# A change to a kernel

A Trainium2 kernel in raw Bass. Each change is traced through the code before it is run; then its result is given, and at the end why.

## The inputs

From the reference program:

~~~python
D_MODEL = 1024
BATCH = 1
SEQ = 512
DEPTH = 2
DEEPNORM_ALPHA = (2 * DEPTH) ** 0.25
DEEPNORM_BETA = (8 * DEPTH) ** -0.25
LN_EPS = 1e-5
ROPE_THETA = 500000.0
ROPE_FRACTION = 4
RWKV_HEAD_DIM = 64
RWKV_DIM = D_MODEL // 2
RWKV_HEADS = RWKV_DIM // RWKV_HEAD_DIM
DECAY_LORA = max(32, int(round(1.8 * D_MODEL ** 0.5 / 32)) * 32)
ICLR_LORA = max(32, int(round(1.8 * D_MODEL ** 0.5 / 32)) * 32)
GATE_LORA = max(32, int(round(0.6 * D_MODEL ** 0.8 / 32)) * 32)
RWKV_GN_EPS = 64e-5
RWKV_PROJ_COLS = 3 * RWKV_DIM + DECAY_LORA + ICLR_LORA + GATE_LORA
MOBA_HEAD_DIM = 128
MOBA_WIDTH = D_MODEL - RWKV_DIM
MOBA_HEADS = MOBA_WIDTH // MOBA_HEAD_DIM
MOBA_BLOCK = 256
MOBA_TOPK = 3
MOBA_Q_CHUNK = 16
AB_IN_COLS = RWKV_PROJ_COLS + 3 * MOBA_WIDTH
AB_OUT_COLS = RWKV_DIM + MOBA_WIDTH
DIL_PAIRS = ((128, 1), (512, 4), (2048, 16))
DIL_GROUPS = len(DIL_PAIRS)
DIL_HEAD_DIM = 128
DIL_HEADS = D_MODEL // DIL_HEAD_DIM
C_WIDTH = DIL_HEADS * DIL_HEAD_DIM
def setup_inputs(seed=0):
    out = dict(first_inputs(seed))
    for name, value in second_inputs(seed + 1).items():
        if name != "x":
            out[name + "_2"] = value
    return out
def setup_inputs(seed=0):
    import zlib
    import numpy as np
    out = dict(_drawn_inputs(seed))
    spreads = {}
    factors = {'ab_w_up': 8.0,
     'ab_a0': 6.435,
     'ab_k_k': 156.455,
     'ab_k_a': 8.0,
     'ab_lnx_g': 8.0,
     'ab_lnx_b': 8.0,
     's5_lambda_re_2': 200.0,
     'mix_gain_2': 3.59,
     'ln_mix_post_2': 3.131,
     'ln_ffn_pre_2': 3.376,
     'ln_ffn_post_2': 48.163,
     's5_lambda_im_2': 24.221,
     's5_b_re_2': 33.704,
     's5_b_im_2': 34.184,
     's5_c_re_2': 34.68,
     's5_c_im_2': 33.864,
     's5_log_dt_2': 24.345}
    for name, (base, spread) in spreads.items():
        noise = np.random.default_rng([zlib.crc32(name.encode()), seed]).standard_normal(out[name].shape)
        drawn = base * np.exp(spread * noise) if base else spread * noise
        out[name] = jnp.asarray(drawn.astype(out[name].dtype))
    for name, factor in factors.items():
        out[name] = (out[name] * factor).astype(out[name].dtype)
    return out
~~~

## The kernel

This version passes the check below. Parts that the changes do not touch are left out, as marked.

~~~python
from collections import namedtuple
from contextlib import ExitStack
import numpy as np
import concourse.bass as bass
from concourse import mybir
F32 = mybir.dt.float32
F32R = mybir.dt.float32r
BF16 = mybir.dt.bfloat16
ALU = mybir.AluOpType
ACT = mybir.ActivationFunctionType
AX = mybir.AxisListType
P = 128
# ... lines 13 to 20 left out
C = 64
NCH = T // C
# ... lines 23 to 35 left out
    at, out = 0, {}
# ... lines 37 to 77 left out
    both = lambda m: np.concatenate([m, m], 0)
# ... lines 79 to 98 left out
class Core:
    def __init__(self, nc, io, ctx):
# ... lines 101 to 113 left out
        at, size = at_of("W"), KT * P * 4
# ... lines 115 to 119 left out
        self.banks = ctx.enter_context(nc.psum_tensor("banks", [P, 8, T], F32))
        self.psum = [self.banks[:, i, :] for i in range(8)]
# ... lines 122 to 161 left out
    def __init__(self, core, name, at=None, end=None):
        core.stage += 1
        self.core, self.nc, self.tag = core, core.nc, f"{name}{core.stage}_"
        self.ctx = ExitStack()
        self.own, self.cleared = [], []
        self.at, self.end = at_of("S") if at is None else at, end_of("W") if end is None else end
# ... lines 168 to 178 left out
        at, self.at = self.at, self.at + (n + 31) // 32 * 32
        assert self.at <= self.end, (self.tag, name, self.at - self.end)
        return self.nc.alloc_sbuf_tensor_at(self.tag + name, shape, dt, offset=at)
    def placed(self, name, shape, at, dt=F32):
# ... lines 183 to 189 left out
        self.cleared, self.core.to_clear = self.core.to_clear, []
# ... lines 191 to 207 left out
def inv_root(act, out, src, sem, bias=0.0, scale=1.0):
    done(act, act.activation(out, src, ACT.Ln, bias=bias, scale=scale), sem)
# ... lines 210 to 220 left out
class Plain(Evac):
    def __init__(self, Z, off=0):
        self.Z, self.off = Z, off
    def act(self, act, core, b, i):
        act.activation(self.Z[:, b + self.off, :], core.bank(i), ACT.Copy).then_inc(core.freed(i), 1)
# ... lines 226 to 247 left out
    def __init__(self, hh, hl, n, before=None):
        self.hh, self.hl, self.before = hh, hl, before
# ... lines 250 to 272 left out
class Gated(Evac):
    pair = 2
    def __init__(self, hh, hl, rms, before=None):
        self.hh, self.hl, self.rms, self.before = hh, hl, rms, before
# ... lines 277 to 281 left out
    def act(self, act, core, b, i):
# ... lines 283 to 289 left out
        act.activation(self.hh[:, m, :], self.prod[:], ACT.Copy).then_inc(self.s.hidden_hi, 1)
# ... lines 291 to 311 left out
class Shift(Evac):
    def __init__(self, Z, at, order, params_in, tiles):
        self.Z, self.at, self.order, self.params_in, self.tiles = Z, at, order, params_in, tiles
# ... lines 315 to 319 left out
    def act(self, act, core, b, i):
# ... lines 321 to 324 left out
        act.activation(self.tmp[b % 2][:, 1:T + 1], core.bank(i), ACT.Copy).then_inc(core.freed(i), 1)
# ... lines 326 to 340 left out
class MobaTiles(Evac):
    def __init__(self, Z, at):
        self.Z, self.at = Z, at
# ... lines 344 to 346 left out
    def act(self, act, core, b, i):
        h, r = divmod(b, 3)
        act.activation(self.Z[:, 15 + 4 * r + h, :], core.bank(i), ACT.Copy, scale=1.0 if r else P ** -0.5).then_inc(core.freed(i), 1)
# ... lines 350 to 366 left out
class Moba:
    FROM = 3
    def __init__(self, core, st, Z, O, tiles, cast):
        self.core, self.Z, self.O, self.tiles, self.cast = core, Z, O, tiles, cast
# ... lines 371 to 379 left out
        core, s = self.core, self.s
# ... lines 381 to 390 left out
        core, s = self.core, self.s
# ... lines 392 to 399 left out
    def turn(self, pe, i, h, qb):
        core, s = self.core, self.s
# ... lines 402 to 408 left out
        core, s = self.core, self.s
# ... lines 410 to 417 left out
    def pe(self, pe, j):
        if self.item(j - 1):
            self.turn(pe, *self.item(j - 1))
# ... lines 421 to 428 left out
    def act(self, act, j):
        core, s = self.core, self.s
        if self.item(j - 2) and self.item(j - 2)[2] == NT - 1:
            i, h, qb = self.item(j - 2)
            act.wait_ge(s.mixed, i + 1)
            act.activation(self.O[:, 4 + h, :], core.psum[6], ACT.Copy).then_inc(s.mixed_out, 1)
        if self.item(j - 1):
# ... lines 436 to 440 left out
            act.activation(self.probt[:, 0:n], core.psum[4][:, 0:n], ACT.Copy).then_inc(s.turned_out, 1)
        if self.item(j):
            i, h, qb = self.item(j)
            if qb == 0:
# ... lines 445 to 447 left out
                act.activation(self.vtok[h % 2], core.psum[5].rearrange("p (b k) -> p b k", k=P), ACT.Copy).then_inc(s.vtok_out, 1)
# ... lines 449 to 454 left out
        core, s = self.core, self.s
# ... lines 456 to 464 left out
class RwkvInputs:
    def __init__(self, core, st, Z, small, norm, gate, AR, elast, shift, moba):
        self.core, self.Z, self.shift, self.moba, self.norm = core, Z, shift, moba, norm[:]
# ... lines 468 to 483 left out
        core, s = self.core, self.s
# ... lines 485 to 522 left out
    def act(self, act, j):
        core, s, Z = self.core, self.s, self.Z
# ... lines 525 to 552 left out
        if j == 26:
# ... lines 554 to 558 left out
            for c in range(4):
                act.wait_ge(s.gate_in, c + 1)
                act.activation(self.gate[:, c, :], core.bank(self.moba.b0 + 23 + c), ACT.Copy).then_inc(s.gate_out, 1)
    def dve(self, dve, j):
        core, s, k, a, kk = self.core, self.s, self.k, self.a, self.kk
# ... lines 564 to 584 left out
        if j == 23:
            dve.wait_ge(s.kk_sum, 4)
            dve.tensor_scalar(self.norm, core.banks[:, 3:7, :], 1e-24, None, ALU.max).then_inc(s.clamped, 1)
# ... lines 588 to 618 left out
        self.core = core
# ... lines 620 to 633 left out
        core = self.core
# ... lines 635 to 637 left out
        core = self.core
# ... lines 639 to 648 left out
class LayerNorm:
    shifts = True
    def __init__(self, core, st, tag, gain, bias, parts, rms=False, spill=None):
        self.core, self.gain, self.bias, self.spill = core, gain, bias, spill
# ... lines 653 to 664 left out
    def mean_of(self, k, cols):
# ... lines 666 to 669 left out
        return self.core.banks[:, SHIFT_BANK:MEAN_BANK + 1, HALVES[0]]
# ... lines 671 to 673 left out
        core = self.core
# ... lines 675 to 682 left out
        core = self.core
# ... lines 684 to 687 left out
        core = self.core
# ... lines 689 to 711 left out
        core, s, Y = self.core, self.s, self.core.Y
# ... lines 713 to 726 left out
        core, s = self.core, self.s
# ... lines 728 to 735 left out
        core, s, Y, line = self.core, self.s, self.core.Y, self.core.line
# ... lines 737 to 746 left out
        core, s, line = self.core, self.s, self.core.line
# ... lines 748 to 795 left out
        core, s, Y, line = self.core, self.s, self.core.Y, self.core.line
# ... lines 797 to 859 left out
class RmsPost:
    shifts = False
    def __init__(self, core, st, tag, post, parts=None, pre=None, restored=None):
        self.core, self.post, self.pre, self.restored = core, post, pre, restored
# ... lines 864 to 875 left out
        core = self.core
# ... lines 877 to 893 left out
        core, s = self.core, self.s
# ... lines 895 to 901 left out
        core, s, line = self.core, self.s, self.core.line
# ... lines 903 to 907 left out
    def act_last(self, act, evac, whole):
        core, s, line = self.core, self.s, self.core.line
        def square(h):
            i, cols = self.b0 + KD - 1 + h, HALVES[h]
            if isinstance(evac, Plain):
                act.activation(core.Y[:, KD - 1, cols], core.bank(i)[:, cols], ACT.Copy).then_inc(core.freed(i), 1)
# ... lines 914 to 919 left out
        def high(i):
            k, cols = self.items[i]
            act.wait_ge(s.x, i + 1)
            act.activation(self.xh[:, k, cols], core.X[:, k, cols], ACT.Copy, scale=core.param(self.pre, k)).then_inc(self.src_hi, 1)
# ... lines 924 to 942 left out
        core, s, X, Y, line = self.core, self.s, self.core.X, self.core.Y, self.core.line
# ... lines 944 to 1003 left out
class Split:
    items = None
    late = None
    def __init__(self, st, src, parts, landed=None):
        self.src, self.landed = src, landed
# ... lines 1009 to 1011 left out
    def high(self, act, k):
        if self.landed:
            act.wait_ge(self.landed[k], 16)
        act.activation(self.xh[:, k, :], self.src[:, k, :], ACT.Copy).then_inc(self.src_hi, 1)
# ... lines 1016 to 1024 left out
class Begun:
# ... lines 1026 to 1028 left out
        self.src, self.begun, self.rest, self.last = src, begun, rest, last
# ... lines 1030 to 1032 left out
    def high(self, act, k):
        act.activation(self.xh[:, k, :], self.src[:, k, :], ACT.Copy).then_inc(self.src_hi, 1)
# ... lines 1035 to 1041 left out
        self.src_lo, self.before = lo, before
# ... lines 1043 to 1047 left out
    def __init__(self, core, st, tag, n_blocks, kts, segments, source, norm=None, beside=(), ring=GEMM_BANKS, ahead=()):
        self.core, self.source, self.norm, self.beside = core, source, norm, beside
# ... lines 1050 to 1070 left out
class Chain:
    def __init__(self, core, st, parts, aside=None, aside_at=8, split_before=False, split_on=False, begun=None, onward=None, entered=False):
        self.core, self.parts, self.aside, self.aside_at = core, parts, aside, aside_at
# ... lines 1074 to 1081 left out
        core = self.core
# ... lines 1083 to 1094 left out
        core, upto = self.core, min(self.splits + RAW, len(self.core.stream))
        for u in range(core.n_loaded, upto):
            self.load(sp, u)
        core.n_loaded = upto
    def high(self, act, u):
        core = self.core
        n = core.stream[u][1] * P
        more = sum(PIECES - 1 for p in core.in_pieces if p % RAW == u % RAW and p <= u)
        act.wait_ge(core.w_landed[u % RAW], 16 * (u // RAW + 1 + more))
        act.activation(core.w_hi[u % SLOTS][:, 0:n], core.raw[u % RAW][:, 0:n], ACT.Copy).then_inc(core.hi_ready, 1)
    def low(self, dve, u):
        core = self.core
# ... lines 1107 to 1110 left out
    def act(self, act):
        core, first = self.core, self.parts[0].source
# ... lines 1113 to 1120 left out
        for part in self.parts:
# ... lines 1122 to 1124 left out
            for j in range(part.n):
                u = part.u0 + j
                if part.norm and j == part.n - 1:
# ... lines 1128 to 1130 left out
                    continue
# ... lines 1132 to 1150 left out
    def dve(self, dve):
        core, first = self.core, self.parts[0].source
# ... lines 1153 to 1164 left out
        for part in self.parts:
# ... lines 1166 to 1169 left out
            for j in range(part.n):
                u = part.u0 + j
                if part.norm and j == part.n - 1:
# ... lines 1173 to 1177 left out
                    continue
# ... lines 1179 to 1207 left out
    def pe(self, pe):
        core = self.core
        if self.begun:
            self.begun.pe(pe)
        for part in self.parts:
# ... lines 1213 to 1217 left out
            for j in range(part.n_outer, part.n):
                u = part.u0 + j
                b, i = divmod(j, part.U)
                if self.entered and u == self.u0:
                    continue
# ... lines 1223 to 1226 left out
                if part.norm and b == KD - 1:
                    self.in_halves(pe, part, j, before)
                    continue
# ... lines 1230 to 1253 left out
        core, (xh, xl) = self.core, self.onward
        u, bank = core.n_units, GEMM_BANKS[core.ring_at]
# ... lines 1256 to 1265 left out
    def in_halves(self, pe, part, j, before):
        core, src, u, i = self.core, part.source, part.u0 + j, j % part.U
        banks = core.bank(part.b0 + KD - 1), core.bank(part.b0 + KD)
        hi, lo = self.slot(u)
        def products(h, k):
            w, kk, cols = slice(k * P, (k + 1) * P), before + k, HALVES[h]
            bank, last = banks[h][:, cols], i == part.U - 1 and k == part.kts[i] - 1
# ... lines 1273 to 1290 left out
    def by_items(self, pe, part):
        core, src = self.core, part.source
        units = range(part.n_outer)
        banks = [core.bank(part.b0 + i) for i in units]
        for n, (k, cols) in enumerate(src.items):
            w, last = slice(k * P, (k + 1) * P), n == len(src.items) - 1
            for i in units:
# ... lines 1298 to 1303 left out
                pe.matmul(banks[i][:, cols], hi[:, w], src.xh[:, k, cols], start=n == 0, stop=False, skip_group_check=True)
                pe.matmul(banks[i][:, cols], lo[:, w], src.xh[:, k, cols], start=False, stop=False, skip_group_check=True)
# ... lines 1306 to 1308 left out
            for i in units:
                hi, lo = self.slot(part.u0 + i)
                mm = pe.matmul(banks[i][:, cols], hi[:, w], src.xl[:, k, cols], start=False, stop=last, skip_group_check=True)
# ... lines 1312 to 1314 left out
        core, part = self.core, self.parts[0]
        src, bank, w = part.source, core.bank(part.b0 + i), slice(k * P, (k + 1) * P)
# ... lines 1317 to 1326 left out
    def rest(self, pe, part):
        core, src = self.core, part.source
        units = range(part.n_outer)
        banks = [core.bank(part.b0 + i) for i in units]
        for k in src.rest:
            n, w = src.order.index(k), slice(k * P, (k + 1) * P)
            pe.wait_ge(src.src_hi, n + 1)
            for i in units:
                hi, lo = self.slot(part.u0 + i)
                pe.matmul(banks[i], hi[:, w], src.xh[:, k, :], start=False, stop=False)
                pe.matmul(banks[i], lo[:, w], src.xh[:, k, :], start=False, stop=False)
            pe.wait_ge(src.src_lo, n + 1)
            for i in units:
                hi, lo = self.slot(part.u0 + i)
                mm = pe.matmul(banks[i], hi[:, w], src.xl[:, k, :], start=False, stop=n == KD - 1)
                if n == KD - 1:
                    mm.then_inc(core.unit_used, 1)
    def outer(self, pe, part):
# ... lines 1345 to 1347 left out
        core, src = self.core, part.source
        units = range(part.n_outer)
        banks = [core.bank(part.b0 + i) for i in units]
        if part.u0 and isinstance(src, Split):
            keep_busy(core, pe, SHIFT_BANK, 3)
        for k in range(KD):
            w = slice(k * P, (k + 1) * P)
            for i in units:
# ... lines 1356 to 1359 left out
                if i == 0:
                    pe.wait_ge(src.src_hi, k + 1)
                pe.matmul(banks[i], hi[:, w], src.xh[:, k, :], start=k == 0, stop=False)
                pe.matmul(banks[i], lo[:, w], src.xh[:, k, :], start=False, stop=False)
            for side, steps in part.ahead:
                if k < len(steps):
                    side.middle(pe, steps[k][0])
            pe.wait_ge(src.src_lo, k + 1)
            for i in units:
                hi, lo = self.slot(part.u0 + i)
                mm = pe.matmul(banks[i], hi[:, w], src.xl[:, k, :], start=False, stop=k == KD - 1)
                if k == KD - 1:
                    mm.then_inc(core.unit_used, 1)
            for side, steps in part.ahead:
                if k < len(steps):
                    side.pe(pe, steps[k][0])
                    for j in steps[k][1:]:
                        side.middle(pe, j)
                        side.pe(pe, j)
    def run(self, st, pool=None, sync_first=None, sync=None, scalar_first=None, scalar_last=None):
        block = st.block(pool)
        @block.sync
        def _(sp):
            if sync_first:
                sync_first(sp)
            self.loads(sp)
            if sync:
                sync(sp)
        @block.scalar
        def _(act):
            if scalar_first:
                scalar_first(act)
            self.act(act)
            if scalar_last:
                scalar_last(act)
        @block.vector
        def _(dve):
            self.dve(dve)
        @block.tensor
        def _(pe):
            self.pe(pe)
DECAY = float(np.exp(-0.5))
Programs = namedtuple("Programs", "act dve pe")
PIECES = 4
def rwkv(core, st, Z, O, gate, AR, elast, chain, mixed):
    nc, Y = core.nc, core.Y
    half = lambda e: slice(64 * e, 64 * e + 64)
    timed = lambda c: half(c % 2)
    tokens = lambda ap: ap.rearrange("p c n t -> p (c n t)").rearrange("p (a n e t) -> p a n e t", a=2, n=NCH, e=2)
    tok_of = lambda ap, c, e, n: tokens(ap)[timed(c), c // 2, n, e]
    heads = [(2 * q + b, q, b, e) for q in range(2) for b in range(2) for e in range(2)]
    chunked = lambda ap: ap.rearrange("p c (n t) -> p c n t", t=C)
    grouped = lambda ap: ap.rearrange("p c t -> p (c t)").rearrange("p (a h e m t) -> p a h e m t", a=2, h=2, e=2, t=C)
    groups = [(a, h) for a in range(2) for h in range(2)]
    of_head = lambda ap, c, e, n: ap[timed(c), c // 2, n // 4, e, n % 4]
    of_chunk = lambda ap, n: ap[:, :, n // 4, :, n % 4, :]
    paired = lambda ap: ap.rearrange("p (q b) t -> p q b t", b=2)
    rows = lambda ap: ap.rearrange("p b m t -> p (b m t)")
    tokB, tokK = (st.placed(n, [P, 4, NCH, C], at_of("S") + (8 + 4 * i) * TILE) for i, n in enumerate(("tokB", "tokK")))
    tokA = st.placed("tokA", [P, 4, NCH, C], LINE_AT(0))
    tokV = chunked(Z[:, 8:12, :])
    Q = st.placed("Q", [P, 2, 2, 4, C], Z1_AT + 13 * TILE)
    states, SAs = Q[:, 0], Q[:, 1]
    squares = st.placed("squares", [P, T], Z1_AT + 12 * TILE)
    inverse, starts, centred = (st.placed(n, shape, at_of("Y") + i * TILE) for n, i, shape in
                                (("inverse", 4, [P, 2, T]), ("starts", 6, [P, 2, 4, C]), ("centred", 7, [P, P])))
    r, k, v = Z[:, 0:4, :], Z[:, 4:8, :], Z[:, 8:12, :]
    lw, a, kk = Z[:, 15:19, :], Z[:, 19:23, :], Z[:, 23:27, :]
    at, rt = AR[:, :, :, 0, :], AR[:, :, :, 1, :]
    bt, kt, bonus = chunked(a), chunked(k), O[:, 0:4, :]
    Nt, X, XT = grouped(kk), grouped(k), grouped(Y[:, 0:4, :])
    Arb, Aak, Ark = grouped(lw), grouped(a), grouped(r)
    s = st.sems("copied bonus_ready preset shifted gated gate_scaled const_ready "
                "tok tok_out pairs masked x_first "
                "q_ready q_out x_prod x_sum x_turned "
                "d_ready d_out xd_ready xd_out a_ready a_out sa_ready sa_out h_ready h_out start_ready states_in y_ready y_out "
                "squared var log inv y_scaled", "rwkv_")
    PAIR_BANKS, TOK_BANKS = (slice(0, 2), slice(2, 4)), (slice(4, 6), slice(6, 8))
    PAIR_BANK, TOK_BANK = ((0, 1), (2, 3)), ((4, 5), (6, 7))
    Q_BANK, X_BANK, D_BANKS, XD_BANKS = (6, 7), (2, 3), (4, 5, 4, 5), (0, 1, 4, 5)
# ... lines 1440 to 1445 stand in the diff
    SPANS = [(0, 1), (2, 3), (4, 5), (6,), (7,)]
    DONE = [2, 4, 6, 7, 8]
    def span_of(flat, i, n=None):
        if len(SPANS[i]) == 1:
            return flat[:, 256 * (i % 2):256 * (i % 2) + 256].rearrange("p (c t) -> p c t", t=C)
        both = flat.rearrange("p (c n t) -> p c n t", n=2, t=C)
        return both if n is None else both[:, :, n % 2]
    def chunks_of(ap, i):
        n = SPANS[i][0]
        return ap[:, :, n] if len(SPANS[i]) == 1 else ap[:, :, n:n + 2]
    two_banks = lambda banks: core.banks[:, banks, 0:2 * C].rearrange("p b (q t) -> p q b t", t=C)
    def lvl(name, i):
        m = core.const(name)[:, i * C:(i + 1) * C]
        return m.rearrange("p (o u t) -> p o u t", o=1, u=1).broadcast_to([P, 2, 4, C])
    in_group = lambda bank: core.psum[bank].rearrange("p (e m t) -> p e m t", e=2, t=C)
    of_bank = lambda e, m: slice((4 * e + m) * C, (4 * e + m + 1) * C)
    in_chunk = [(b, m, e) for e in range(2) for m in range(4) for b in range(2)]
    source, u0 = mixed.source, mixed.u0
    ident = core.const("ident")
    for i in range(RAW):
        chain.paces[u0 + RAW + i] = [(s.q_ready, 3 + PIECES * i + j) for j in range(PIECES)]
        core.in_pieces.append(u0 + RAW + i)
    level0 = core.const("lmask")[:, 0:C].bitcast(mybir.dt.uint32).rearrange("p (o u t) -> p o u t", o=1, u=1).broadcast_to([P, 2, 4, C])
    MASKED = [3, 6, 8, 10, 13, 16, 18, 20]
    def scalar(act):
        for c in range(2):
            act.activation(bonus[:, c, :], core.psum[3 + c], ACT.Copy).then_inc(s.copied, 1)
        for a_, h in groups:
            act.activation(XT[:, a_, h], lvl("lmask", 6), ACT.Copy).then_inc(s.preset, 1)
        for i, (what, c) in enumerate(TOK):
# ... lines 1476 to 1483 stand in the diff
        for c in range(4):
            act.activation(O[:, c, :], O[:, c, :], ACT.Identity, bias=core.param("gnb", c)).then_inc(s.shifted, 1)
            act.wait_ge(s.d_ready, c + 1)
            act.activation(Aak[:, groups[c][0], groups[c][1]], in_group(D_BANKS[c]), ACT.Copy).then_inc(s.d_out, 1)
        for c in range(4):
            act.wait_ge(s.xd_ready, c + 1)
            act.activation(Aak[:, groups[c][0], groups[c][1]], in_group(XD_BANKS[c]), ACT.Copy).then_inc(s.xd_out, 1)
        for k in source.begun:
            source.high(act, k)
        def answer(n):
            act.wait_ge(s.y_ready, n + 1)
            banks = H_BANKS if n == NCH - 1 else Y_BANKS
            act.activation(paired(at[:, :, n]), two_banks(banks), ACT.Copy).then_inc(s.y_out, 1)
        def square(n):
            i = min(n // 2, 3) + (n == 7)
            if i:
                act.wait_ge(s.var, i if i < 4 else 3)
            act.wait_ge(s.y_out, n + 1)
            act.activation(span_of(squares, i, n), at[:, :, n], ACT.Square).then_inc(s.squared, 1)
        def logs(i):
            inv = span_of(inverse[:, i % 2], i)
            act.wait_ge(s.var, i + 1)
            if i > 1:
                act.wait_ge(s.y_scaled, 3 * (i - 2) + 1)
            width = 4 * C * len(SPANS[i])
            src = core.psum[VAR_BANK][:, 0:width]
            src = src.rearrange("p (c t) -> p c t", t=C) if len(SPANS[i]) == 1 else src.rearrange("p (c n t) -> p c n t", n=2, t=C)
            act.activation(inv, src, ACT.Ln, bias=core.param("eps_gn"), scale=1.0 / 64).then_inc(s.log, 1)
            act.wait_ge(s.log, i + 1)
            act.activation(inv, inv, ACT.Exp, scale=-0.5).then_inc(s.inv, 1)
        for n in range(NCH):
            answer(n)
            if n in (2, 4, 6):
                logs(n // 2 - 1)
            square(n)
            for c in {2: (0,), 3: (1, 2, 3)}.get(n, ()):
                act.wait_ge(s.gated, c + 1)
                act.activation(gate[:, c, :], gate[:, c, :], ACT.Copy, scale=core.param("gng", c)).then_inc(s.gate_scaled, 1)
        logs(3)
        logs(4)
        act.wait_ge(s.y_scaled, 3 * len(SPANS))
    def vector(dve):
        dve.tensor_tensor(bonus[:, 2:4], core.banks[:, 5:7, :], v[:, 2:4], ALU.mult).then_inc(s.bonus_ready, 1)
        dve.scalar_tensor_tensor(centred[:], core.const("blk"), -1.0 / 64, ident, ALU.mult, ALU.add).then_inc(s.const_ready, 1)
        def products(p):
            return core.banks[:, PAIR_BANKS[p % 2], :].rearrange("p b (m u) -> p b m u", u=P)
        for a_ in range(2):
            for h in range(2):
                p, g = 4 * a_ + h, 2 * a_ + h
                pairs = products(p)
                dve.wait_ge(s.pairs, p + 1)
                dve.tensor_tensor(Nt[:, a_, h], pairs[:, :, :, 0:C], lvl("rmask", 0), ALU.mult).then_inc(s.masked, 1)
                dve.tensor_tensor(Arb[:, a_, h], pairs[:, :, :, C:P], lvl("rmask", 1), ALU.mult).then_inc(s.masked, 1)
                dve.wait_ge(s.preset, g + 1)
                dve.copy_predicated(XT[:, a_, h], level0, pairs[:, :, :, 0:C]).then_inc(s.masked, 1)
            if not a_:
                dve.wait_ge(s.copied, 2)
                dve.tensor_tensor(bonus[:, 0:2], bonus[:, 0:2], v[:, 0:2], ALU.mult).then_inc(s.bonus_ready, 1)
            dve.wait_ge(s.tok, tok_at("b", a_))
            for h in range(2):
                p = 4 * a_ + 2 + h
                pairs = products(p)
                dve.wait_ge(s.pairs, p + 1)
                dve.tensor_tensor(Aak[:, a_, h], pairs[:, :, :, 0:C], lvl("rmask", 2), ALU.mult).then_inc(s.masked, 1)
                dve.tensor_tensor(Ark[:, a_, h], pairs[:, :, :, C:P], lvl("rmask", 3), ALU.mult).then_inc(s.masked, 1)
            dve.wait_ge(s.tok, tok_at("k", a_))
            dve.wait_ge(s.masked, MASKED[4 * a_ + 1])
            for h in range(2):
                dve.transpose(rows(X[:, a_, h]), rows(XT[:, a_, h])).then_inc(s.x_first, 1)
        for i in range(3):
            chain.low(dve, u0 + i)
        for n in range(1, 22):
            if n <= 20:
                l, c = divmod(n + 3, 4)
                dve.wait_ge(s.q_ready, n)
                if n > 2:
                    dve.wait_ge(s.x_prod, n - 2)
                dve.tensor_tensor(Q[:, c % 2], in_group(Q_BANK[c % 2]), lvl("lmaskt", l), ALU.mult).then_inc(s.q_out, 1)
            if n > 1:
                c = (n - 2) % 4
# ... lines 1564 to 1572 left out
        def question(n):
# ... lines 1574 to 1577 left out
            asked = core.banks[:, pair, 2 * C * i:2 * C * i + 2 * C].rearrange("p b (q t) -> p q b t", t=C)
# ... lines 1579 to 1596 left out
        def finish(i, step):
            y, inv = chunks_of(at, i), span_of(inverse[:, i % 2], i)
            o, g = chunks_of(chunked(O[:, 0:4, :]), i), chunks_of(chunked(gate), i)
            if step == 0:
                dve.wait_ge(s.inv, i + 1)
                dve.tensor_tensor(y, y, inv, ALU.mult).then_inc(s.y_scaled, 1)
            if step == 1:
                dve.wait_ge(s.gate_scaled, 4)
                dve.wait_ge(s.y_scaled, 3 * i + 1)
                dve.tensor_tensor(y, y, g, ALU.mult).then_inc(s.y_scaled, 1)
            if step == 2:
                dve.wait_ge(s.y_scaled, 3 * i + 2)
                dve.tensor_tensor(o, o, y, ALU.add).then_inc(s.y_scaled, 1)
        question(1)
        question(2)
        state(0)
        start(1)
        question(3)
        question(4)
        told(1)
        gated(0)
        state(1)
        start(2)
        source.low(dve, 4)
        source.low(dve, 5)
        told(2)
        question(5)
        question(6)
        source.low(dve, 6)
        state(2)
        start(3)
        gated(1)
        told(3)
        question(7)
        gated(2)
        state(3)
        start(4)
        gated(3)
        told(4)
        source.low(dve, 7)
        finish(0, 0)
        state(4)
        start(5)
        told(5)
        state(5)
        start(6)
        finish(0, 1)
        told(6)
        finish(0, 2)
        finish(1, 0)
        state(6)
        start(7)
        told(7)
        for i, steps in ((1, (1, 2)), (2, (0, 1, 2)), (3, (0, 1, 2)), (4, (0, 1, 2))):
            for step in steps:
                finish(i, step)
    def tensor(pe):
        def pair(p, of, a_, h):
            banks = PAIR_BANK[p % 2]
            if p == 1:
                pe.wait_ge(s.copied, 1)
            if p > 1:
                pe.wait_ge(s.masked, MASKED[p - 2])
            for m in range(4):
                for b in range(2):
                    c, n = 2 * a_ + b, 4 * h + m
                    for e in range(2):
                        mm = pe.matmul(core.psum[banks[e]][timed(c), m * P:(m + 1) * P], of[half(e), c, n],
                                       AR[half(e), c, n].rearrange("p a t -> p (a t)"), start=True, stop=True)
            mm.then_inc(s.pairs, 1)
        def tok(i):
            what, a_ = TOK[i]
            banks, src = TOK_BANK[i % 2], TOK_IN[what]
            if i < 2:
                pe.wait_ge(s.copied, 2)
                pe.wait_ge(s.bonus_ready, 1)
            else:
                pe.wait_ge(s.tok_out, i - 1)
            if what == "v":
                pe.wait_ge(s.const_ready, 1)
            turn = centred[:] if what == "v" else ident
# ... lines 1678 to 1684 stand in the diff
            pe.wait_ge(s.masked, MASKED[4 * a_ + 2 + h])
            pe.wait_ge(s.tok_out, tok_at("v", a_))
            if g > 1:
                pe.wait_ge(s.d_out, g - 1)
            for b, m, e in in_chunk:
                c, n = 2 * a_ + b, 4 * h + m
                mm = pe.matmul(core.psum[D_BANKS[g]][timed(c), of_bank(e, m)], of_head(Aak, c, e, n), tok_of(tokV, c, e, n), start=True, stop=True)
            mm.then_inc(s.d_ready, 1)
        pair(0, bt, 0, 0)
        pair(1, bt, 0, 1)
        tok(0)
        tok(1)
        pair(2, kt, 0, 0)
        pair(3, kt, 0, 1)
        tok(2)
        pair(4, bt, 1, 0)
        pair(5, bt, 1, 1)
        tok(3)
        tok(4)
        pair(6, kt, 1, 0)
        pair(7, kt, 1, 1)
        tok(5)
        tok(6)
        tok(7)
        for g in range(2):
            values_in(g)
        def level_products(n, g):
            last = n > 16
            a_, h = groups[g]
            pe.wait_ge(s.q_out, n)
            if n > 4:
                pe.wait_ge(s.x_turned, n - 4)
            if n > 2:
                pe.wait_ge(s.x_sum, n - 2)
            for b, m, e in in_chunk:
                rows_ = timed(b)
                q, xt = Q[rows_, g % 2, e, m], XT[rows_, a_, h, e, m]
                mm = pe.matmul(core.psum[X_BANK[g % 2]][rows_, of_bank(e, m)], q if last else xt, xt if last else q, start=True, stop=True)
            mm.then_inc(s.x_prod, 1)
        n = 0
        for l in range(1, 6):
            for g in range(4):
                n += 1
                a_, h = groups[g]
                pe.wait_ge(s.x_first, g + 1)
                if n < 3:
                    pe.wait_ge(s.tok_out, 8)
                if l > 1:
                    pe.wait_ge(s.x_sum, n - 4)
                if n > 2:
                    pe.wait_ge(s.q_out, n - 2)
                for b, m, e in in_chunk:
                    rows_ = timed(b)
                    mm = pe.matmul(core.psum[Q_BANK[g % 2]][rows_, of_bank(e, m)], Nt[rows_, a_, h, e, m], X[rows_, a_, h, e, m], start=True, stop=True)
                mm.then_inc(s.q_ready, 1)
                if n > 1:
                    if n < 4:
                        pe.wait_ge(s.masked, MASKED[-1])
                    level_products(n - 1, (g - 1) % 4)
                if n in (5, 7):
                    pe.wait_ge(s.masked, MASKED[-1])
                    values_in((n - 1) // 2)
        level_products(n, 3)
        for g, (a_, h) in enumerate(groups):
            pe.wait_ge(s.x_sum, 17 + g)
            pe.wait_ge(s.d_out, 4)
            for b, m, e in in_chunk:
                rows_ = timed(b)
                mm = pe.matmul(core.psum[XD_BANKS[g]][rows_, of_bank(e, m)], XT[rows_, a_, h, e, m], Aak[rows_, a_, h, e, m], start=True, stop=True)
            mm.then_inc(s.xd_ready, 1)
        def asked(ns, banks):
            for i, n in enumerate(ns):
                for c, q, b, e in heads:
                    mm = pe.matmul(core.psum[banks[b]][half(e), (2 * i + q) * C:(2 * i + q + 1) * C], tok_of(tokA, c, e, n), of_head(XT, c, e, n),
                                   start=True, stop=True)
            mm.then_inc(s.a_ready, 1)
        def told(n):
            pe.wait_ge(s.a_out, n)
            pe.wait_ge(s.h_out, n)
            for c, q, b, e in heads:
                mm = pe.matmul(core.psum[e][timed(c), q * C:(q + 1) * C], at[half(e), c, n], states[half(e), n % 2, c], start=True, stop=True)
            mm.then_inc(s.sa_ready, 1)
        answers = lambda n, c, e: SAs[timed(c), n % 2, c - c % 2 + e] if n else of_head(Aak, c, e, 0)
# ... lines 1768 to 1860 left out
        self.core, self.x = core, x
# ... lines 1862 to 1870 left out
        core, s, x, l = self.core, self.s, self.x, self.l
# ... lines 1872 to 1881 left out
        core, s, x, l, cum, parts, mid = self.core, self.s, self.x, self.l, self.cum, self.parts, self.mid
# ... lines 1883 to 1912 left out
class Forget:
    FROM = 8
    def __init__(self, core, st, q, k, v, gates, at):
        self.core, self.q, self.k, self.v, self.gates = core, q, k, v, gates
# ... lines 1917 to 1933 left out
        core, s = self.core, self.s
# ... lines 1935 to 1946 left out
    def turn(self, pe, i):
        core, s = self.core, self.s
# ... lines 1949 to 1958 left out
        core, s = self.core, self.s
# ... lines 1960 to 1969 left out
    def answer(self, pe, j):
# ... lines 1971 to 1973 left out
        if 1 <= i <= 16:
            self.turn(pe, i - 1)
# ... lines 1976 to 1983 left out
    def act(self, act, j):
        core, s = self.core, self.s
        i = self.item(j)
        if 0 <= i < 2:
            act.wait_ge(s.vturned, i + 1)
            act.activation(self.vtok[i][:], core.psum[7].rearrange("p (b k) -> p b k", k=P), ACT.Copy).then_inc(s.vtok_out, 1)
        if 1 <= i <= 16:
# ... lines 1991 to 1994 left out
            act.activation(self.probt[:, 0:(qb + 1) * P], core.psum[7][:, 0:(qb + 1) * P], ACT.Copy).then_inc(s.turned_out, 1)
# ... lines 1996 to 2004 left out
        if 1 <= i <= 16:
# ... lines 2006 to 2008 left out
            act.activation(self.v[rows, h // 2, qb * P:(qb + 1) * P], core.psum[7][rows, 0:P], ACT.Copy).then_inc(s.mixed_out, 1)
# ... lines 2010 to 2012 left out
        core, s = self.core, self.s
# ... lines 2014 to 2029 left out
        at = at_of("H") + 2 * PIECE[1] * TILE
# ... lines 2031 to 2033 left out
class Prepare:
    LOGS, SUMS, CONV = 19, 20, 21
    def __init__(self, core, st, Z, scan, to):
        self.core, self.Z, self.scan, self.to = core, Z, scan, to
        self.s = st.sems("log logsig b conv delta", "late_")
    def act(self, act, j):
        core, s, tmp, f = self.core, self.s, self.to.first, self.Z[:, 2:4, :]
# ... lines 2041 to 2048 left out
    def dve(self, dve, j):
        core, s, tmp, b, f = self.core, self.s, self.to.first, self.to.b, self.Z[:, 2:4, :]
# ... lines 2051 to 2057 left out
        if 0 <= c < 3:
            conv, z = self.to.conv[:, c, :], self.Z[:, 10 + c, :]
# ... lines 2060 to 2066 left out
    def pool(self, gp):
        s, b = self.s, self.to.b
        gp.wait_ge(s.b, 2)
        for i, (m, to) in enumerate(((1, self.to.first), (2, self.to.second))):
            if i:
                gp.wait_ge(self.scan.s.x_used, 6)
            d, bb = Hgrn.blocks(to[:], m), Hgrn.blocks(b[:], m)
# ... lines 2074 to 2096 left out
class Mlstm:
    PAIRED = (0, 2, 1, 3)
    def __init__(self, core, st, Z, source, low, conv, at):
        self.core, self.Z, self.conv = core, Z, conv
# ... lines 2101 to 2109 left out
        self.s = st.sems("rows_out rows_in lows_in ones conv sig silu vt tok_out scores diag weight weight_done heads_sum low_out den_out inv h_out", "ml_")
# ... lines 2111 to 2123 left out
    def turn(self, pe):
        core, s, ml = self.core, self.s, slice(32, 36)
# ... lines 2126 to 2133 left out
    def score(self, pe, i):
        core, s = self.core, self.s
# ... lines 2136 to 2138 left out
        if i == 0:
            pe.wait_ge(s.silu, 2)
            pe.wait_ge(s.tok_out, 5)
# ... lines 2142 to 2148 left out
        core, s = self.core, self.s
# ... lines 2150 to 2158 left out
    def values(self, act):
        core, s = self.core, self.s
        for h in range(4):
            c, rows = h // 2, HALF_ROWS[h % 2]
            act.wait_ge(s.vt, c + 1)
            act.activation(self.vaug[:, h, :, rows], core.psum[3 + c].rearrange("p (b k) -> p b k", k=P)[:, :, rows], ACT.Copy).then_inc(s.tok_out, 1)
        act.wait_ge(s.vt, 3)
        act.activation(self.gtok[:], core.psum[5][:, 0:4 * NT].rearrange("p (b k) -> p b k", k=4), ACT.Copy).then_inc(s.tok_out, 1)
# ... lines 2167 to 2173 left out
    def weight(self, act, i):
# ... lines 2175 to 2178 left out
        if i == 0:
            act.wait_ge(s.tok_out, 5)
# ... lines 2181 to 2184 left out
        core, s = self.core, self.s
# ... lines 2186 to 2216 left out
        core, s = self.core, self.s
# ... lines 2218 to 2230 left out
        core, s = self.core, self.s
# ... lines 2232 to 2234 left out
class Hgrn:
    LEVELS = (1, 2, 4, 8, 16, 32)
    def __init__(self, core, st, Z, made):
        self.core, self.b = core, made.b
        at = lambda n, i, shape: st.placed("hg_" + n, [P, 2, *shape], at_of("S") + i * TILE)
        self.kk, self.ke = at("k", 0, [T]), at("ke", 4, [T])
        self.W = [at(f"W{i}", 8 + 4 * i, [T]) for i in range(2)]
        self.qe, self.S = at("qe", 2, [T]), at("S", 6, [NCH, C])
# ... lines 2243 to 2247 left out
        self.s = st.sems("k rest decays last qe_done ke_done delta expd half pairs masked "
                         "tok tok_out products states o_ready o_out", "hg_")
# ... lines 2250 to 2254 left out
    def values_out(self, act, c):
        act.wait_ge(self.s.tok, c + 1)
        act.activation(self.tokV[:, c], self.core.psum[c].rearrange("p (n t) -> p n t", t=C), ACT.Copy).then_inc(self.s.tok_out, 1)
    def keys_out(self, act, c):
        act.wait_ge(self.s.tok, 3 + c)
        act.activation(self.tokK[:, c], self.core.psum[2].rearrange("p (n t) -> p n t", t=C), ACT.Copy).then_inc(self.s.tok_out, 1)
# ... lines 2261 to 2273 left out
    def out(self, act, c):
        act.wait_ge(self.s.o_ready, 1)
        act.activation(self.core.Y[:, 2 + c, :], self.core.psum[c], ACT.Copy).then_inc(self.s.o_out, 1)
# ... lines 2277 to 2311 left out
    def gather(self, dve, i):
        core, s = self.core, self.s
        m = 6 if i == 0 else i - 1
        mask = core.const("lmask")[:, m * C:(m + 1) * C].rearrange("p (o t) -> p o t", o=1)
        bank = core.banks[:, 0:2, :].rearrange("p c (n t) -> p (c n) t", t=C)
        to = self.S[:].rearrange("p c n t -> p (c n) t")
        dve.wait_ge(s.pairs, i + 1)
        if i == 0:
            dve.tensor_tensor(to, bank, mask.broadcast_to([P, 2 * NCH, C]), ALU.mult).then_inc(s.masked, 1)
        else:
# ... lines 2322 to 2324 left out
            dve.copy_predicated(later(to), later(mask.bitcast(mybir.dt.uint32)).broadcast_to([P, 2 * NCH, C // (2 * m), m]),
                                later(bank)).then_inc(s.masked, 1)
    def states(self, dve):
        core, s = self.core, self.s
# ... lines 2329 to 2340 left out
    def diagonal(self, pe):
        pe.wait_ge(self.s.tok_out, 2)
# ... lines 2343 to 2349 left out
    def turn_keys(self, pe, c):
        pe.wait_ge(self.s.ke_done, 1)
        if c:
            pe.wait_ge(self.s.tok_out, 3)
# ... lines 2354 to 2365 left out
    def products(self, pe):
        core, s = self.core, self.s
        pe.wait_ge(s.tok_out, 4)
# ... lines 2369 to 2376 left out
        core, s = self.core, self.s
# ... lines 2378 to 2390 left out
class HeadTiles(Evac):
# ... lines 2392 to 2397 left out
    def timed(r, ap):
        return ap.rearrange("p (b i c) -> p b c i", b=NT, c=4) if r == 0 else ap.rearrange("p (j c) -> p c j", c=4) if r < 3 else ap
# ... lines 2400 to 2403 left out
    def act(self, act, core, b, i):
# ... lines 2405 to 2414 left out
        act.activation(self.laid(r, z), self.timed(r, core.bank(i)), ACT.Copy, scale=P ** -0.5 if r < 3 else 1.0).then_inc(core.freed(i), 1)
    def dve(self, dve, core, b, i):
# ... lines 2417 to 2421 left out
        laid, timed = (lambda ap: self.laid(r, ap)), (lambda ap: self.timed(r, ap))
# ... lines 2423 to 2426 left out
        dve.tensor_tensor(laid(self.cs), laid(z), timed(core.const("ropec", rows)), ALU.mult).then_inc(self.s.turned, 1)
        dve.wait_ge(self.s.swapped, n + 1)
        dve.tensor_tensor(laid(self.sn), laid(self.sw), timed(core.const("ropes", rows)), ALU.mult).then_inc(self.s.turned, 1)
        dve.wait_ge(self.s.turned, 2 * n + 2)
        dve.tensor_tensor(z, self.cs, self.sn, ALU.add).then_inc(self.s.roped, 1)
class Dilated:
# ... lines 2433 to 2438 left out
        self.core, self.ring = core, ring
# ... lines 2440 to 2447 left out
        self.tiles = HeadTiles(self)
# ... lines 2449 to 2460 left out
        at = self.STATS + 8 * ("negmax", "sum", "lse", "other", "factor").index(kind)
# ... lines 2462 to 2510 left out
    def turn(self, pe, h, n):
# ... lines 2512 to 2538 left out
    def pe(self, pe, j):
        for h, n in self.heads_at(j, (6, 7, 8)):
            self.turn(pe, h, n)
# ... lines 2542 to 2556 left out
    def act(self, act, j):
# ... lines 2558 to 2562 left out
        for h, _ in self.heads_at(j, (1,)):
# ... lines 2564 to 2566 left out
            act.activation(self.rekeyed.rearrange("p (c j) -> p c j", c=4), self.tile(h, 3).rearrange("p (j c) -> p c j", c=4),
                           ACT.Copy).then_inc(s.rekeyed, 1)
        for h, half in self.heads_at(j, (4, 5)):
# ... lines 2570 to 2572 left out
            to = self.vres if half else self.vnat
            act.activation(to, core.psum[5].rearrange("p (b k) -> p b k", k=P), ACT.Copy).then_inc(s.vtok_out, 1)
        for h, n in self.heads_at(j, (6, 7, 8)):
# ... lines 2576 to 2579 left out
            act.activation(self.probt[:, cols], core.psum[4][:, cols], ACT.Copy).then_inc(s.turned_out, 1)
        for h, r in self.heads_at(j, (0, 1, 2, 3)):
# ... lines 2582 to 2585 left out
            for e in range(2):
# ... lines 2587 to 2589 left out
                to = (self.band if i < 4 else self.res)[h % 2]
                ins = act.activation(to[:, at:at + n], bank[:, 2 * e * P:2 * e * P + n], ACT.Exp, bias=self.stat(h, "negmax")[:, i:i + 1],
# ... lines 2592 to 2596 left out
        for h, _ in self.heads_at(j, (9,)):
            act.wait_ge(s.mixed, 3 * h + 3)
            act.activation(self.in_time(self.xh[:, h, :]), self.result(), ACT.Copy).then_inc(s.src_hi, 1)
# ... lines 2600 to 2719 left out
class HeadNorms:
# ... lines 2721 to 2748 left out
    def total(self, pe, k):
# ... lines 2750 to 2752 left out
        else:
            pe.wait_ge(self.hgrn.s.tok_out, 4)
# ... lines 2755 to 2777 left out
def late_mixers(core, st, Z, gates, made, chain, restore):
# ... lines 2779 to 2964 left out
    def tensor(pe):
        hgrn.turn_values(pe, 0)
        hgrn.turn_values(pe, 1)
        mlstm.turn(pe)
# ... lines 2969 to 3140 left out
class S5Scan:
# ... lines 3142 to 3184 left out
    def act(self, act, j):
        if j == self.TURN_AT:
# ... lines 3187 to 3189 left out
            for rows, to in (HALF_ROWS, HALF_ROWS[::-1]):
                act.dma_start(turned[to, :, :], u[rows, :, :]).then_inc(self.s.u_turned, 16)
# ... lines 3192 to 3489 left out
~~~

## The check

Each version is built for the chip and then run in the instruction-level simulator with its race detector on. The run must end, and the outputs must be finite and agree with the reference within bounds. A version can fail by a data race, a semaphore race, a deadlock, NaN or inf, wrong values, a read of memory that it has not written, or a refusal by the build. The simulator fills memory that was never written with NaN and refuses most reads of bytes that still belong to an earlier tile. The race detector takes semaphore waits and drains, with what follows from them, as order. Queue order serves between TensorE's matmuls and transposes, except in the row-tile case below; on another engine it does not order a compute instruction's write after an earlier compute instruction's read, whatever the distance. It also counts as data races, when nothing orders them, two engines on one PSUM bank and 32-partition quadrant, reads included; two matmuls from different row tiles of one tiling mode into one bank and quadrant; and two Pool instructions in which different Q7 cores both read or both write the same 16 partitions, the cores being counted from each operand's start partition. A wait on an engine's compute instruction covers its earlier compute instructions. Most reads of SBUF or PSUM bytes last written under another tensor's name are refused, padding included.

## Change 1, to the kernel above

~~~diff
--- before.py
+++ after.py
@@ -1440,6 +1440,7 @@
     SA_BANKS, H_BANKS, Y_BANKS = slice(0, 2), slice(2, 4), slice(4, 6)
     H_BANK, Y_BANK, VAR_BANK = (2, 3), (4, 5), 6
     TOK = [("b", 0), ("k", 0), ("a", 0), ("b", 1), ("k", 1), ("a", 1), ("v", 0), ("v", 1)]
+    APART = (1, 3, 5, 7)
     TOK_IN = {"b": bt, "k": kt, "a": at, "v": chunked(v)}
     TOK_OUT = {"b": tokB, "k": tokK, "a": tokA, "v": tokV}
     tok_at = lambda what, a: TOK.index((what, a)) + 1
@@ -1476,8 +1477,10 @@
             act.wait_ge(s.tok, i + 1)
             if what == "v":
                 act.wait_ge(s.bonus_ready, 2)
-            act.activation(TOK_OUT[what][:, 2 * c:2 * c + 2], core.banks[:, TOK_BANKS[i % 2], :].rearrange("p b (n t) -> p b n t", t=C),
-                           ACT.Copy).then_inc(s.tok_out, 1)
+            to = TOK_OUT[what][:, 2 * c:2 * c + 2]
+            if i in APART:
+                to = to.rearrange("p b n t -> p (b n t)").rearrange("p (n e t) -> p e n t", e=2, t=C)
+            act.activation(to, core.banks[:, TOK_BANKS[i % 2], :].rearrange("p b (n t) -> p b n t", t=C), ACT.Copy).then_inc(s.tok_out, 1)
             if 2 <= i < 5:
                 chain.high(act, u0 + i - 2)
         act.wait_ge(s.bonus_ready, 2)
@@ -1678,7 +1681,11 @@
             for n in range(NCH):
                 for b in range(2):
                     c = 2 * a_ + b
-                    mm = pe.matmul(core.psum[banks[n // 4]][timed(c), n % 4 * P:(n % 4 + 1) * P], src[:, c, n], turn, start=True, stop=True)
+                    if i not in APART:
+                        mm = pe.matmul(core.psum[banks[n // 4]][timed(b), n % 4 * P:(n % 4 + 1) * P], src[:, c, n], turn, start=True, stop=True)
+                        continue
+                    for e in range(2):
+                        mm = pe.matmul(core.psum[banks[e]][timed(b), n * C:(n + 1) * C], src[half(e), c, n], turn[half(e), half(e)], start=True, stop=True)
             mm.then_inc(s.tok, 1)
         def values_in(g):
             a_, h = groups[g]
~~~

### Trace

1. The diff, hunk by hunk.
 - Hunk 1 adds `APART = (1, 3, 5, 7)`, a tuple of indices into `TOK`: ("k",0), ("b",1), ("a",1), ("v",1).
 - Hunk 2, in `scalar`, keeps the ACT copy out of `core.banks[:, TOK_BANKS[i % 2], :]`. For i in APART its destination view is regrouped as `(n e t) -> e n t`. It touches tokB, tokK, tokA, tokV and `s.tok_out`.
 - Hunk 3, in `tok(i)` on TensorE, leaves even i as one K=128 matmul, with `timed(b)` in place of `timed(c)`. Odd i becomes two K=64 matmuls per (n, b) into `banks[e]`, columns n*64 to n*64+63. It touches banks 6 and 7 and `s.tok`.

2. Even i: does `timed(b)` equal `timed(c)`? `timed = lambda c: half(c % 2)` and c = 2a+b, so c % 2 = b. The addresses are the same, and the even calls are unchanged.

3. Which banks do the odd calls use? `banks = TOK_BANK[i % 2]` with `TOK_BANK = ((4, 5), (6, 7))` gives (6, 7) for all of 1, 3, 5 and 7.
 - First trip, i=1: n=0, b=0, e=0 writes bank 6, partitions 0-63, columns 0-63. With e=1 it writes bank 7, same partitions and columns.
 - Middle trip: n=4, b=1 writes partitions 64-127, columns 256-319 of banks 6 and 7.
 - Last trip: n=7, b=1, e=1 writes bank 7, columns 448-511, ending exactly at T=512.
 No matmul crosses a bank, and all 512 columns of both banks are filled on all 128 partitions.

4. Are the operands legal? `src[half(e), c, n]` is [64, 64] and `turn[half(e), half(e)]` is [64, 64]; both start at partition 64e. The output starts at partition 64b. The Trainium skill's tensor engine page takes the row tile from the operands' start partition and the column tile from the output's, at 0/32/64/96, so (64e, 64b) is allowed. M=64 gives 64 output partitions, matching `timed(b)`. `ident` and `centred[:]` are both 128 wide.

5. Do two row tiles meet in one bank and quadrant? The two e values run side by side, and queue order does not serve across row tiles of one tiling mode. Within a call, row tile 0 goes only to bank 6 and row tile 64 only to bank 7, through `core.psum[banks[e]]`. Between odd calls the assignment is the same, so calls 1, 3, 5, 7 never swap tiles. The index that varies over one bank is b, which selects the column tile and therefore different quadrants. The collision does not arise there.

6. Who writes banks 6 and 7 next with another row tile? The level loop writes `core.psum[Q_BANK[g % 2]][rows_, ...]` with operands on `rows_ = timed(b)`. At n=2, g=1, b=0, row tile 0 writes bank 7, partitions 0-63, which row tile 64 of `tok(7)` wrote. Is that ordered? `if n < 3: pe.wait_ge(s.tok_out, 8)` stands before n=1 and n=2. The eighth increment comes from the ACT copy after `act.wait_ge(s.tok, 8)`, which waits on the last matmul of `tok(7)`. The chain is complete.
 `values_in` for g=0 and 1 writes `D_BANKS` 4 and 5, which only even K=128 calls filled. It waits `tok_at("v", 0)` = 7, covering `tok(6)`, the last user of 4 and 5. The `pair` calls stay in banks 0-3.

7. What precedes `tok(1)` on banks 6 and 7? The waits are `s.copied >= 2` and `s.bonus_ready >= 1`; the latter's DVE instruction reads `core.banks[:, 5:7, :]`, so bank 6 is released. Bank 7's last writer lies in lines left out. The set of bytes written by `tok(1)` is unchanged; the tiling mode is new, and for e=1 the row tile. No printed line shows a pending 64-row matmul into bank 7.

8. Reuse of banks within the calls: `tok(3)` waits `s.tok_out >= 2`, meaning copies 0 and 1 are done, so both banks of `tok(1)` have been read. `tok(5)` waits 4 and `tok(7)` waits 6. Each copy reads both banks, so one count covers both. Meanwhile ACT reads banks 4 and 5 while TensorE fills 6 and 7, which are different banks.

9. Is one increment enough with two row tiles? `mm.then_inc(s.tok, 1)` stays on the last matmul, n=7, b=1, e=1. The tensor engine page says matmuls start and complete in order, tiled ones included, and the check lets a wait on an instruction cover its earlier ones. The e=0 matmuls are covered. The count per call is still 1, so `tok_at` and all waits on `s.tok` and `s.tok_out` hold.

10. Does the layout come out right? Formerly PSUM held flat n*128 + e*64 + k, copied straight. Readers use `tok_of`: `(a n e t)`, offset a*1024 + n*128 + e*64 + t. Now PSUM holds e*512 + n*64 + k, read as [P, 2, 8, 64] over (e, n, t).
 The destination `to` has flat length 2*8*64 = 1024 and view e, n, t with steps 64, 128, 1. Test: e=1, n=3, k=5 has source 512+192+5 = 709 and destination 64+384+5 = 453, and the reader's 3*128+64+5 = 453 agrees. Last: e=1, n=7, k=63 gives 1023 on both sides.
 The shapes agree, there are three free dims, and the first merge runs over contiguous dims, as `tokens` already does with the same tensors, tokV included.

11. Are the values the same when the off-diagonal blocks of `turn` are dropped? For `ident` they are zero, so the transpose of each 64-channel half is whole. For `centred`, used at i=7, the build is `blk * (-1/64) + ident`. The body of `blk` is left out. The factor 1/64 and the later `scale=1.0 / 64` with per-head statistics over 64 channels fit a block of one head per half, so the cross blocks are zero. `const_ready` is still waited for at "v".

12. In-place v: `tok(7)` reads `v` tiles 10 and 11 and the copy overwrites the same tiles. The copy waits `s.tok >= 8` and `bonus_ready >= 2`. The permuted destination covers the same 1024 elements per partition, so nothing outside them is touched. DVE's overwrites of `a` and `k` wait `s.tok` for b and k as before, and the counts are unchanged.

13. PSUM bits: every matmul has `start=True, stop=True` and nothing accumulates. Clearing the bank's bits leaves data intact, so columns written earlier in the call survive.

14. Weighing: no fault follows from the printed lines. The riskiest new access is row tile 64's write to bank 7 in `tok(7)`, followed by the level matmul from row tile 0 there; `pe.wait_ge(s.tok_out, 8)` closes it. Residual doubt rests on the unseen `blk` and on bank 7's unseen earlier user. The forecast is that the version passes.

Verdict before the run: it passes the check (chance of passing: 92 in 100).

### Result

The version passed the check. It also gave the right result on a Trainium2 chip.

## Why change 1 passed

A near version failed with a data race:

~~~text
PsumBankConflict: PSUM bank conflict (core 0): PE WRITE(banks) and the earlier PE WRITE(banks) both use PSUM bank 4, partitions 0-31, and nothing orders them: the earlier instruction is PE instruction #833 and engine PE is only synchronized with PE instructions through #800. PSUM collision: two Tensor Engine matmuls from different row tiles (stationary operands at SBUF partitions 0 and 64, tiling mode 64x64) write the same PSUM bank quadrant (partitions 0-63 and 0-63) without ordering. The PE array runs different row tiles of one tiling mode concurrently; on trn2 this is NRT error 1004 (PSUM_COLLISION) at 4 or more fp32 columns per matmul and silently wrong sums at 1-2 columns.
[cut]
~~~

From that version to this one:

~~~diff
--- before.py
+++ after.py
@@ -1441,4 +1441,5 @@
     H_BANK, Y_BANK, VAR_BANK = (2, 3), (4, 5), 6
     TOK = [("b", 0), ("k", 0), ("a", 0), ("b", 1), ("k", 1), ("a", 1), ("v", 0), ("v", 1)]
+    APART = (1, 3, 5, 7)
     TOK_IN = {"b": bt, "k": kt, "a": at, "v": chunked(v)}
     TOK_OUT = {"b": tokB, "k": tokK, "a": tokA, "v": tokV}
@@ -1477,6 +1478,8 @@
             if what == "v":
                 act.wait_ge(s.bonus_ready, 2)
-            act.activation(TOK_OUT[what][:, 2 * c:2 * c + 2], core.banks[:, TOK_BANKS[i % 2], :].rearrange("p b (n t) -> p b n t", t=C),
-                           ACT.Copy).then_inc(s.tok_out, 1)
+            to = TOK_OUT[what][:, 2 * c:2 * c + 2]
+            if i in APART:
+                to = to.rearrange("p b n t -> p (b n t)").rearrange("p (n e t) -> p e n t", e=2, t=C)
+            act.activation(to, core.banks[:, TOK_BANKS[i % 2], :].rearrange("p b (n t) -> p b n t", t=C), ACT.Copy).then_inc(s.tok_out, 1)
             if 2 <= i < 5:
                 chain.high(act, u0 + i - 2)
@@ -1678,11 +1681,10 @@
             for n in range(NCH):
                 for b in range(2):
-                    c, out = 2 * a_ + b, core.psum[banks[n // 4]][timed(b)]
-                    if n % 2:
-                        mm = pe.matmul(out[:, n % 4 * P:(n % 4 + 1) * P], src[:, c, n], turn, start=True, stop=True)
+                    c = 2 * a_ + b
+                    if i not in APART:
+                        mm = pe.matmul(core.psum[banks[n // 4]][timed(b), n % 4 * P:(n % 4 + 1) * P], src[:, c, n], turn, start=True, stop=True)
                         continue
                     for e in range(2):
-                        mm = pe.matmul(out[:, n % 4 * P + 64 * e:n % 4 * P + 64 * e + 64], src[half(e), c, n], turn[half(e), half(e)],
-                                       start=True, stop=True)
+                        mm = pe.matmul(core.psum[banks[e]][timed(b), n * C:(n + 1) * C], src[half(e), c, n], turn[half(e), half(e)], start=True, stop=True)
             mm.then_inc(s.tok, 1)
         def values_in(g):
~~~

The weakest place is the split of one K=128 transpose into two K=64 matmuls. Their operands start at partitions 0 and 64, so they run in different row tiles, yet both write partitions `timed(b)`. The near version took `out = core.psum[banks[n // 4]][timed(b)]` for both e, placing them at columns `n % 4 * P` and `n % 4 * P + 64` of one bank. Its message reports just that: row tiles 0 and 64 in bank 4, partitions 0-63. Bank 4 belongs to even calls, so the pair is likely e=0 and e=1 of an early even n in `tok(0)`. Disjoint columns do not help. The rule, in the message and on the PSUM page, is that TensorE queue order does not serve across row tiles of one tiling mode in one bank and quadrant.

Here `core.psum[banks[e]][timed(b), n * C:(n + 1) * C]` gives row tile 0 bank 6 and row tile 64 bank 7 in every split call. Even calls keep K=128. The `(n e t) -> p e n t` view of the copy's destination restores the token order: source 709 goes to 453. Before the level matmuls swap row tiles in banks 6 and 7, `pe.wait_ge(s.tok_out, 8)` orders them behind the last copy, which itself waited for `tok(7)`.

The trace in hindsight. The forecast was right. Step 5 decided it, by giving each row tile its own bank; step 6 closed the later change of row tile, and step 10 the layout. The recount agrees: waits 2, 4 and 6, offsets 709 to 453, last element 1023 on both sides. Step 7 rested on left-out lines for the earlier user of bank 7, and step 11 inferred the block form of `blk`. The simulator pass settles both for the simulator: no conflict arose and the values agreed. The chip run gave the right result as well.

To carry over. When a K=128 matmul is split into two K=64 matmuls on operands at partitions 0 and 64, check that each row tile writes its own PSUM bank or quadrant, that later users from another row tile wait on the evacuation, and that the copy undoes the new layout.
